# A change to a kernel

A Trainium2 kernel in Tile. Each change is traced through the code before it is run; then its result is given, and at the end why.

## The inputs

From the reference program:

~~~python
D_MODEL = 1024
BATCH = 1
SEQ = 128
DEPTH = 2
DEC_BATCH = 1
DEC_SEQ = 512
PAST_LEN = 128
GRID_W = 64
N_AB = (DEPTH + 1) // 2
N_C = DEPTH // 2
MLA_HEADS = 8
QK_NOPE_DIM = 64
QK_ROPE_DIM = 32
V_HEAD_DIM = 64
Q_LORA_RANK = 384
KV_LORA_RANK = 256
ROPE_BASE = 10000.0
ROPE_AXIS_DIM = QK_ROPE_DIM // 2
Q_BLOCK = 128
ATTN_SCALE = (QK_NOPE_DIM + QK_ROPE_DIM) ** -0.5
GMLP_GROUPS = 8
GMLP_CHUNK = 128
GMLP_WIDTH = D_MODEL // 2
GMLP_GROUP_DIM = GMLP_WIDTH // GMLP_GROUPS
QA_END = Q_LORA_RANK
KVA_END = QA_END + KV_LORA_RANK
KPE_END = KVA_END + QK_ROPE_DIM
IN_AB = KPE_END + 2 * GMLP_WIDTH
MIX_AB = MLA_HEADS * V_HEAD_DIM + GMLP_WIDTH
POOL_WINDOWS = (2, 4, 8, 16)
POOL_GROUP_DIM = D_MODEL // len(POOL_WINDOWS)
D_FF = 4 * D_MODEL
N_MOD = 6
EPS = 1e-6
kernel_name = 'hybrid_mla_gmlp_pool_diffusion_step'
_first_inputs = setup_inputs
_narrow_inputs = setup_inputs
~~~

The reference program's inputs, by name, type and shape:

~~~text
x_prompt: float32 [1, 128, 1024]
x_sample: float32 [1, 512, 1024]
cache_ckv: float32 [1, 1, 128, 256]
cache_kpe: float32 [1, 1, 128, 32]
c: float32 [1, 1024]
c_ctx: float32 [1024]
w_mod: float32 [2, 1024, 6144]
b_mod: float32 [2, 6144]
norm1_g: float32 [2, 1024]
norm2_g: float32 [2, 1024]
w_in_ab: float32 [1, 1024, 1696]
q_a_g: float32 [1, 384]
kv_a_g: float32 [1, 256]
w_q_b: float32 [1, 384, 768]
w_kv_b: float32 [1, 256, 1024]
gmlp_v_g: float32 [1, 512]
w_spatial: float32 [1, 8, 128, 128]
b_spatial: float32 [1, 8, 128]
w_out_ab: float32 [1, 1024, 1024]
w_pool: float32 [1, 4, 256, 256]
pool_scale: float32 [1, 1024]
w_ff1: float32 [2, 1024, 4096]
w_ff2: float32 [2, 4096, 1024]
final_g: float32 [1024]
~~~

## The kernel

This version passes the check below. Parts that the changes do not touch are left out, as marked.

~~~python
from contextlib import ExitStack
import numpy as np
import concourse.bass as bass
import concourse.tile as tile
from concourse import mybir
from concourse._compat import with_exitstack
from concourse.masks import make_identity
F32 = mybir.dt.float32
F32R = mybir.dt.float32r
AF = mybir.ActivationFunctionType
ALU = mybir.AluOpType
AX = mybir.AxisListType
PSUM = bass.MemoryType.PSUM
DRAM = bass.MemoryType.DRAM
D = 1024
KD = D // 128
NS, NP = 512, 128
T = NS + NP
NT = T // 128
NH = 8
NOPE, ROPE, VD = 64, 32, 64
# ... lines 22 to 28 left out
EPS = 1e-6
SCALE = float((NOPE + ROPE) ** -0.5)
PAD = 8
HW = 340
RAWB = 5
POOL_AT = 5
# ... lines 35 to 40 stand in the diff
def segs(c):
    out = []
    if c[0] < NS:
        out.append((c[0], min(c[1], NS), 0))
    if c[1] > NS:
        out.append((max(c[0], NS), c[1], 1))
# ... lines 47 to 50 left out
class Background:
    def __init__(self):
        self.q = []
    def add(self, g):
        self.q.append(g)
    def step(self, n=1):
        while n > 0 and self.q:
# ... lines 58 to 61 left out
            except StopIteration:
                self.q.pop(0)
# ... lines 64 to 66 left out
class Weights:
    def __init__(self, nc, raw):
        self.nc, self.raw = nc, raw
        self.items, self.loaded, self.done = [], 0, 0
        self.raw_live, self.raw_cap, self.tiles, self.live, self.cap = 0, RAWB, {}, 0, 0
        self.raws = {}
        self.slots = None
        self.caps = {}
# ... lines 75 to 80 stand in the diff
    def loads(self):
        while self.loaded < len(self.items):
            key, loads, size, use = self.items[self.loaded]
            self.raw_cap = self.caps.get(key, self.raw_cap)
            if self.raw_live + len(loads) > self.raw_cap:
                return
            ts = []
            for src, shape in loads:
                t = self.raw.tile([128, 1024], F32, tag="raw", name="raw")
# ... lines 90 to 93 left out
                self.nc.sync.dma_start(out=v, in_=src)
                ts.append(t)
# ... lines 96 to 98 left out
    def pump(self, n=1):
        if self.skip:
            self.skip = False
            return
        while n > 0 and self.done < len(self.items):
            key, loads, size, use = self.items[self.done]
            own = self.own.get(key)
            if use is None and own is None and self.live >= self.cap or key == self.hold:
                return
            self.loads()
            if self.done not in self.raws:
                return
            ts = self.raws.pop(self.done)
            if use is None:
                if own is None:
                    w = self.slots.tile([128, 2, 1024], F32R, tag="w", name="w")
                    self.live += 1
                else:
# ... lines 117 to 123 stand in the diff
                rest = None
            else:
                rest = use(ts)
            self.done += 1
            for f in self.later:
                f[0] -= 1
            self.flush(0)
            if rest:
                self.skip = False
                d = self.done
                self.pump()
                rest()
                self.skip = self.done > d
            self.used(len(loads))
            n -= 1
# ... lines 139 to 146 left out
    def need(self, key):
        while key not in self.tiles:
            self.skip = False
            d = self.done
            self.pump(1)
            assert self.done > d, (key, self.items[self.done][0], self.live)
        return self.tiles[key]
    def free(self, key):
        del self.tiles[key]
        self.live -= key not in self.own
@with_exitstack
def body(ctx, tc, a):
    nc = tc.nc
    mm = nc.tensor.matmul
    act = nc.scalar.activation
    vec = nc.vector
    enter = ctx.enter_context
    enter(tc.manual_schedule())
    def pool(name, bufs, side=None, space=None):
        kw = {"reuse_waits": "tile"}
        if side:
            kw["side"] = side
        if space is not None:
            kw["space"] = space
        s = ExitStack()
        p = s.enter_context(tc.tile_pool(name=name, bufs=bufs, **kw))
        return p, s
    const, s_const = pool("const", 1)
    hp, s_hp = pool("hp", 16)
    xp, s_xp = pool("xp", 2)
    rawp, s_raw = pool("rawp", RAWB)
    sc, s_sc = pool("sc", 5)
    dr, s_dr = pool("dr", 1, space=DRAM)
    psa, s_psa = pool("psa", 1, space=PSUM)
    st = Weights(nc, rawp)
    bg = Background()
    def hl(hi, lo, src):
        act(out=hi, in_=src, func=AF.Copy)
        vec.tensor_tensor(out=lo, in0=src, in1=hi.bitcast(F32), op=ALU.subtract)
    NV = a["vecs"].shape[1]
    vecs = const.tile([128, NV], F32, name="vecs")
    cvec = const.tile([128, KD, 2], F32, name="cvec")
    nc.scalar.dma_start(out=cvec, in_=a["cvec"])
    nc.scalar.dma_start(out=vecs, in_=a["vecs"])
    ident = const.tile([128, 128], F32, name="ident")
    make_identity(nc, ident)
    ones = const.tile([128, 1], F32, name="ones")
    nc.gpsimd.memset(ones, 1.0)
    eps = const.tile([128, 1], F32, name="eps")
    nc.gpsimd.memset(eps, EPS)
# ... lines 197 to 205 left out
    sl = const.tile([128, KD, 2], F32, name="sl")
    act(out=sl, in_=cvec, func=AF.Exp, scale=-1.0)
    vec.tensor_scalar(out=sl, in0=sl, scalar1=1.0, scalar2=None, op0=ALU.add)
    vec.reciprocal(sl, sl)
    cs = const.tile([128, KD, 32], F32, name="cs")
    nc.gpsimd.memset(cs, 0.0)
    vec.tensor_tensor(out=cs[:, :, 0:2], in0=cvec, in1=sl, op=ALU.mult)
    modc = {}
    mod_ps = {}
    def mod_use(l, g, k):
        def use(ts):
            if k == 0:
                mod_ps[l, g] = psa.tile([128, 512], F32, tag="mod", name="mod_ps")
            ps = mod_ps[l, g]
            for j in range(4):
                mm(
# ... lines 222 to 226 left out
                    tile_position=(0, 32 * j),
# ... lines 228 to 231 left out
    def mod_end(l, g):
        ps = mod_ps.pop((l, g))
        row = sc.tile([128, 512], F32, tag="modrow", name="modrow", bufs=1)
        vec.tensor_copy(row, ps)
        pt = psa.tile([128, 4, 4, 32], F32, tag="mod", name="mod_pt")
        for i in range(4):
            nc.tensor.transpose(
                pt[:, i, :, :].rearrange("p j c -> p (j c)"), row[:, i * 128:(i + 1) * 128], ident
            )
        m = const.tile([128, 4, 4, 2], F32, name=f"mod{l}{g}")
        b = V["b_mod", l][:, 16 * g:16 * g + 16].rearrange("p (j i) -> p j i", j=4)
        for c in range(2):
            vec.tensor_tensor(
                out=m[:, :, :, c], in0=pt[:, :, :, c].rearrange("p i j -> p j i"), in1=b, op=ALU.add
# ... lines 246 to 249 left out
    def mod_done(l, j, m):
        modc[l, j] = m
        if j == 1 or j == 4:
            gain = V["n1" if j == 1 else "n2", l]
            s = const.tile([128, 8, 2], F32, name=f"s{l}{j}")
# ... lines 255 to 259 left out
        if l == 1 and j == 2:
            gp = const.tile([128, 8, 2], F32, name="gp")
            vec.tensor_tensor(
                out=gp, in0=m, in1=V["pool_scale"].unsqueeze(2).to_broadcast([128, 8, 2]), op=ALU.mult
            )
            vec.tensor_scalar(out=gp[:, 0:2], in0=gp[:, 0:2], scalar1=0.5, scalar2=None, op0=ALU.mult)
            modc[l, j, "p"] = gp
    sel = const.tile([128, 2], F32, name="sel")
# ... lines 268 to 273 stand in the diff
    rows0 = {}
    def mod0_rows(ts, f):
        half = slice(256 * (f % 2), 256 * (f % 2) + 256)
        ps = mod0_ps[:, half]
        for h in range(2):
            for j in range(4):
                mm(
# ... lines 281 to 285 left out
                    tile_position=(0, 32 * j),
                )
        rows0[f] = mod0_row[:, half]
        vec.tensor_copy(rows0[f], ps)
    def mod0_cols(f, p):
        row = rows0.pop(f)
        for i in range(2):
            mm(p[:, 2 * i:2 * i + 2], lhsT=row[:, tok(i)], rhs=sel, start=True, stop=True)
# ... lines 294 to 300 left out
    def add_mod(l, g, ks=range(KD)):
        for k in ks:
            w = a["w_mod"][l, k * 128:(k + 1) * 128, :]
            st.add(
                ("mod", l, g, k),
# ... lines 306 to 311 left out
    def vmod_use(l, j, k):
        def use(ts):
            if k == 0:
                mod_ps[l, j] = [rawp.tile([128, 1024], F32, tag="raw", name=f"acc{c}") for c in range(2)]
            acc, raw = mod_ps[l, j], ts[0]
            w = [cs[:, k, c:c + 1] for c in range(2)]
            if k == 0:
                vec.tensor_scalar(out=acc[0], in0=raw, scalar1=w[0], scalar2=None, op0=ALU.mult)
            else:
                vec.scalar_tensor_tensor(out=acc[0], in0=raw, scalar=w[0], in1=acc[0], op0=ALU.mult, op1=ALU.add)
            if k == KD - 1:
                st.later += [[VM_LAG[0], lambda: vmod_sum(l, j)], [VM_LAG[1], lambda: vmod_end(l, j)]]
            def rest():
                act(out=raw if k else acc[1], in_=raw, func=AF.Copy, scale=w[1])
                if k:
                    nc.gpsimd.tensor_tensor(out=acc[1], in0=acc[1], in1=raw, op=ALU.add)
            return rest
        return use
    def vmod_sum(l, j):
        acc = mod_ps.pop((l, j))
        ps = psa.tile([128, 512], F32, tag="mod", name="mod_ps")
        for q in range(4):
            mm(
                ps[32 * q:32 * q + 32, :], lhsT=one, rhs=acc[q % 2][:, 512 * (q // 2):512 * (q // 2) + 512],
                start=True, stop=True, tile_position=(0, 32 * q),
            )
        row = sc.tile([128, 512], F32, tag="modrow", name="modrow", bufs=1)
        vec.tensor_copy(row, ps)
        mod_ps[l, j] = row
    def vmod_end(l, j):
        row = mod_ps.pop((l, j))
        pt = psa.tile([128, 4, 4, 32], F32, tag="mod", name="vmod_pt")
        for i in range(4):
            nc.tensor.transpose(pt[:, i, :, :].rearrange("p q n -> p (q n)"), row[:, tok(i)], ident)
        m = const.tile([128, 8, 2], F32, name=f"mod{l}{j}")
        for h in range(2):
            b = V["b_mod", l][:, 8 * j + 4 * h:8 * j + 4 * h + 4]
            vec.tensor_tensor(
                out=m[:, 4 * h:4 * h + 4, :], in0=pt[:, :, 2 * h:2 * h + 2, 0],
# ... lines 351 to 353 left out
    def vmods(l):
        for j in range(6):
            for k in range(KD):
                w = a["w_mod"][l, k * 128:(k + 1) * 128, j * 1024:(j + 1) * 1024]
                yield ("mod", l, j, k), [(w, (1024,))], 0, vmod_use(l, j, k)
            yield None
    def tok(t):
        return slice(t * 128, (t + 1) * 128)
    def rows(w, k0, nk, c0, n):
        return w[k0 * 128:(k0 + nk) * 128, c0:c0 + n].rearrange("(k p) n -> p k n", p=128)
# ... lines 364 to 373 left out
    for nm, c0 in (("v", 1184), ("u", 672)):
        for k in range(0, KD, 2):
            st.add((nm, k), [(rows(w_in, k, 2, c0, GW), (2, GW))], 1024)
    for k in range(3):
        st.add(("wq", k), [(a["w_qx"][k * 128:(k + 1) * 128, :], (1024,))], 1024)
    st.add(("ws",), [(a["w_sp"], (1024,))], 1024)
    for k in range(2):
        st.add(("wkv", k), [(a["w_kvx"][k * 128:(k + 1) * 128, :], (1024,))], 1024)
    add_mod(0, 1)
    add_mod(0, 2)
    st.hold = ("mod", 0, 1, 0)
# ... lines 385 to 399 left out
    for l in range(2):
        add_w1(l, 0)
        vm = vmods(1)
        for b in range(1, NFB + 1):
            n0 = len(st.items)
# ... lines 405 to 407 left out
            if l == 0:
                ws, st.items[n0:] = st.items[n0:], []
                for i, w in enumerate(ws):
                    st.items.append(w)
                    v = next(vm, None) if VM_AT[0] <= 8 * b + i < VM_AT[1] else None
                    if v:
                        st.items.append(v)
                        st.caps.setdefault(v[0], RAWB - 2)
    def new_x():
        hs = [xp.tile([128, 4, T], F32, tag="X", name=f"x{i}") for i in range(2)]
        return [hs[k // 4][:, k % 4, :] for k in range(KD)], hs
    x, xh = new_x()
# ... lines 420 to 426 stand in the diff
    junk = tq.rearrange("p a t -> p (a t)")[:, 0:1024]
    xr = right.tile([128, KD, T], F32, tag="vn", name="xr")
    xts = xr.rearrange("p k t -> p (k t)").rearrange("p (t n) -> p t n", t=NT)
    for t in range(NT):
        xt = xts[:, t, :]
        nc.sync.dma_start(out=xt, in_=a["x"][tok(t), :])
        act(out=junk, in_=xt, func=AF.Square, accum_out=ssx[:, t:t + 1])
        for q in range(2):
            pt = psp.tile([128, 4, 128], F32, tag="z", name="xt_ps")
            for i in range(4):
                nc.tensor.transpose(pt[:, i, :], xt[:, tok(4 * q + i)], ident)
            vec.tensor_copy(xh[q][:, :, tok(t)], pt)
    st.loads()
    def rsqrt_cols(ss, n, dim, nm, scale=1.0):
        y, t, v = (sc.tile([128, 8], F32, tag="m", name=nm + i, bufs=10)[:, 0:n] for i in "ytv")
        vec.tensor_scalar(out=v, in0=ss, scalar1=1.0 / dim, scalar2=EPS, op0=ALU.mult, op1=ALU.add)
        act(out=y, in_=v, func=AF.Sqrt)
        vec.reciprocal(y, y)
        vec.tensor_tensor(out=t, in0=y, in1=v, op=ALU.mult)
        vec.scalar_tensor_tensor(out=t, in0=t, scalar=-0.5, in1=y, op0=ALU.mult, op1=ALU.mult)
        vec.scalar_tensor_tensor(out=y, in0=t, scalar=1.5, in1=y, op0=ALU.add, op1=ALU.mult)
        if scale != 1.0:
            vec.tensor_scalar(out=y, in0=y, scalar1=scale, scalar2=None, op0=ALU.mult)
        return y
    def subtiles(c):
        n = c[1] - c[0]
        out = [(o, 0) for o in range(0, n - 127, 128)]
        if n % 128:
            out.append((n - 128, 128 - n % 128))
        return out
    def spread(R, y, c):
        for j, (o, skip) in enumerate(subtiles(c)):
            mm(
# ... lines 460 to 462 left out
    class Norm:
        n_made = 0
        def __init__(self, x, c, eng=None):
# ... lines 466 to 469 left out
            self.seen, self.last = 0, []
            self.nm = f"nrm{Norm.n_made}"
            self.psum = lambda: psa.tile([128, 512], F32, tag="a", name="R_ps")
        def new(self, nm):
            return sc.tile([128, 332], F32, tag="n", name=nm)[:, 0:self.n]
        def square(self, k):
            if self.pairs is None:
                q = self.new("sq")
            else:
                if self.seen % 2 == 0:
                    self.pairs.append(new_hc("sq").bitcast(F32))
# ... lines 481 to 486 left out
            elif self.seen < KD - 1:
                self.wait.append(q)
                if self.eng is nc.gpsimd:
                    self.add()
            else:
                self.last.append(q)
# ... lines 493 to 496 left out
        def rest(self):
# ... lines 498 to 501 left out
            for j, (o, _) in enumerate(sub):
                for i, q in enumerate([self.acc] + self.last):
                    mm(cols[:, j:j + 1], lhsT=q[:, o:o + 128], rhs=ones, start=(i == 0), stop=(i == 2))
# ... lines 505 to 513 left out
    def norm_h(N, s, sh, H):
# ... lines 515 to 517 left out
        for k in range(KD + 1):
            if k < KD:
                t = N.new("ht")
                ts.append(t)
                H.append(new_hc(f"h{k}"))
                for c0, c1, m in segs(c):
                    v = slice(c0 - c[0], c1 - c[0])
                    vec.scalar_tensor_tensor(
                        out=t[:, v], in0=x[k][:, c0:c1], scalar=s[:, k, m:m + 1], in1=N.R[:, v],
# ... lines 527 to 529 left out
            if k:
                for c0, c1, m in segs(c):
                    v = slice(c0 - c[0], c1 - c[0])
                    vec.scalar_tensor_tensor(
                        out=H[k - 1][:, 1, v], in0=ts[k - 1][:, v], scalar=sh[:, k - 1, m:m + 1],
                        in1=H[k - 1][:, 0, v].bitcast(F32), op0=ALU.add, op1=ALU.subtract,
# ... lines 536 to 541 stand in the diff
    C0 = ((0, 332), (332, T))
    vec.tensor_reduce(
        out=sel, in_=ident.rearrange("p (j q) -> p q j", j=4)[:, 0:2, :], op=ALU.add, axis=AX.X
    )
    vec.tensor_scalar(out=b1, in0=V["b_mod", 0][:, 8:16], scalar1=1.0, scalar2=None, op0=ALU.add)
    rx = rsqrt_cols(ssx, NT, D, "rx")
    Rx = psa.tile([128, 512], F32, tag="a", name="Rx_ps")
    spread(Rx, rx, (0, NS))
    misc = psp.tile([128, 512], F32, tag="z", name="misc_ps")
    spread(misc[:, 0:NP], rx[:, 4:], (NS, T))
    H = [(new_h(f"hh{k}"), new_h(f"hl{k}")) for k in range(KD)]
    s, sh = modc[0, 1, "s"], modc[0, 0]
    def first_h(k):
        for c0, c1, m, R in ((0, NS, 0, Rx), (NS, T, 1, misc[:, 0:NP])):
            hi, lo = (t[:, c0:c1] for t in H[k])
            xv, b = xr[:, k, c0:c1], sh[:, k, m:m + 1]
            vec.scalar_tensor_tensor(
                out=xv, in0=x[k][:, c0:c1], scalar=s[:, k, m:m + 1], in1=R, op0=ALU.mult, op1=ALU.mult
            )
            act(out=hi, in_=xv, func=AF.Identity, bias=b)
# ... lines 562 to 564 left out
    def low(k, m):
        c0, c1 = (0, NS) if m == 0 else (NS, T)
        vec.scalar_tensor_tensor(
            out=H[k][1][:, c0:c1], in0=xr[:, k, c0:c1], scalar=sh[:, k, m:m + 1],
            in1=H[k][0][:, c0:c1].bitcast(F32), op0=ALU.add, op1=ALU.subtract,
        )
    def mm3(ps, st_, mv, first, last):
        mm(ps, lhsT=st_[0], rhs=mv[0], start=first, stop=False)
        mm(ps, lhsT=st_[0], rhs=mv[1], start=False, stop=False)
        mm(ps, lhsT=st_[1], rhs=mv[0], start=False, stop=last)
    def z_block(nm, items, n, pre=None):
        ps = [psp.tile([128, 512], F32, tag="z", name=f"{nm}_ps") for _ in range(NT)]
        for k0, nk in items:
            w = st.need((nm, k0))
            for k in range(k0, k0 + nk):
# ... lines 580 to 582 left out
                for t in range(NT):
                    mm3(
                        ps[t][:, 0:n],
                        (H[k][0][:, tok(t)], H[k][1][:, tok(t)]),
# ... lines 587 to 593 left out
            if k0 != items[-1][0]:
                st.pump(2)
        return ps
    gkv = right.tile([128, RKV], F32, name="gkv")
    kcs = right.tile([128, 2, NS // 128, ROPE], F32, name="kcs")
    kpe = right.tile([128, 6, ROPE], F32, name="kpe")
    ps_kv = [psp.tile([128, 512], F32, tag="z", name="kv_ps") for _ in range(NT)]
    def kv_step(k):
# ... lines 602 to 605 left out
        for t in range(NT):
            mm3(
                ps_kv[t][:, 0:n],
                (H[k][0][:, tok(t)], H[k][1][:, tok(t)]),
# ... lines 610 to 615 left out
    st.pump(2)
    for f in range(KD + KV_LAG):
        if f < KD:
            if f < KD - 1:
                while f + 1 not in rows0:
                    st.pump()
# ... lines 622 to 625 left out
        if f + 1 in KV_AT:
            st.pump()
# ... lines 628 to 651 left out
        vec.tensor_tensor(out=rot[:, 0], in0=kpe[:, 1:5, :], in1=kcs[:, 0], op=ALU.mult)
# ... lines 653 to 657 left out
        vec.tensor_tensor(out=kpe[:, 1:5, :], in0=rot[:, 0], in1=rot[:, 1], op=ALU.add)
# ... lines 659 to 674 left out
    def ckv_post():
        for j in range(6):
# ... lines 677 to 679 left out
            hi = ckvT[0][:, :, tok(j)]
            act(out=hi, in_=p, func=AF.Copy)
            vec.tensor_tensor(out=ckvT[1][:, :, tok(j)], in0=p, in1=hi.bitcast(F32), op=ALU.subtract)
# ... lines 683 to 685 left out
    qaT = [right.tile([128, 3, T], F32R, name=f"qaT{i}") for i in range(2)]
    ps_qa = {(m, c): psp.tile([128, 512], F32, tag="z", name="qa_ps") for m in range(3) for c in C0}
    for k0 in range(0, KD, 2):
        w = st.need(("qa", k0))
        for k in (k0, k0 + 1):
            o = (k - k0) * RQ
            for m in range(3):
                for c in C0:
# ... lines 694 to 703 left out
        if k0 < KD - 2:
            st.pump(2)
    bg.drain()
    ug = [xp.tile([128, NT, GW], F32, tag="X", name=f"ug{i}") for i in range(2)]
    ssq = ug[0].rearrange("p t n -> p (t n)")[:, 0:T]
    qs = ug[1].rearrange("p t n -> p (t n)")[:, 0:3 * T].rearrange("p (m n) -> p m n", m=3)
    for m in range(3):
        for c in C0:
            dst, p = qs[:, m, c[0]:c[1]], ps_qa[m, c][:, 0:c[1] - c[0]]
            if c is C0[0]:
                act(out=dst, in_=p, func=AF.Copy)
            else:
                vec.tensor_copy(dst, p)
    def qa_post():
        for m in range(3):
            g = V["q_a_g"][:, m:m + 1]
            act(out=qaT[0][:, m, :], in_=qs[:, m, :], func=AF.Copy, scale=g)
# ... lines 721 to 725 left out
            vec.scalar_tensor_tensor(
                out=qaT[1][:, m, :], in0=qs[:, m, :], scalar=g, in1=qaT[0][:, m, :].bitcast(F32),
                op0=ALU.mult, op1=ALU.subtract,
# ... lines 729 to 731 left out
        p = psa.tile([128, 512], F32, tag="a", name="ssq_ps")
        for t in range(NT):
            mm(p[:, t:t + 1], lhsT=ssq[:, tok(t)], rhs=ones, start=True, stop=True)
        rq = rsqrt_cols(p[:, 0:NT], NT, RQ, "rq", SCALE)
        yield "stop"
        for c, j0 in (((0, NS), 0), ((NS, T), 4)):
            R = psa.tile([128, 512], F32, tag="a", name="Rq_ps")[:, 0:c[1] - c[0]]
# ... lines 739 to 747 left out
    ssv = const.tile([128, NT], F32, name="ssv")
    vn = right.tile([128, 2, NT, GW], F32R, tag="vn", name="vn")
    for t in range(NT):
        act(out=ug[1][:, t, :], in_=ps_v[t], func=AF.Gelu_apprx_tanh)
    def v_post():
        for t in range(NT):
            junk = sc.tile([128, 512], F32, tag="modrow", name="junk5", bufs=1)
# ... lines 755 to 760 left out
            vec.scalar_tensor_tensor(out=v, in0=v, scalar=rv_[:, t:t + 1], in1=gv, op0=ALU.mult, op1=ALU.mult)
            hl(vn[:, 0, t, :], vn[:, 1, t, :], v)
            yield
    bg.add(v_post())
    ps_u = z_block("u", [(k, 2) for k in range(0, KD, 2)], GW)
    for t in range(NT):
# ... lines 767 to 777 stand in the diff
        for c in C0:
            n = c[1] - c[0]
            p = psp.tile([128, 512], F32, tag="z", name="q_ps")[:, 0:n]
            for k in range(3):
                w = st.need(("wq", k))
                mm3(
                    p,
                    (w[:, 0, tok(h)], w[:, 1, tok(h)]),
                    (qaT[0][:, k, c[0]:c[1]], qaT[1][:, k, c[0]:c[1]]),
                    k == 0,
                    k == 2,
                )
# ... lines 790 to 796 stand in the diff
    for k in range(3):
        st.free(("wq", k))
    bg.drain()
    ws = st.need(("ws",))
    for g in range(8):
        p = psp.tile([128, NT, 64], F32, tag="z", name="gm_ps")
        mm3(
            p,
            (ws[:, 0, tok(g)], ws[:, 1, tok(g)]),
# ... lines 806 to 808 left out
        )
        u = ug[0][:, :, g * 64:(g + 1) * 64]
        vec.scalar_tensor_tensor(out=u, in0=p, scalar=V["b_s"][:, g:g + 1], in1=u, op0=ALU.add, op1=ALU.mult)
    st.free(("ws",))
    wkv = [st.need(("wkv", k)) for k in range(2)]
    s_wk.close()
    s_r1.close()
    kvp, s_kv = pool("kvp", 1)
    kT = [kvp.tile([128, NH, NKEY], F32R, name=f"kT{i}") for i in range(2)]
    vv = kvp.tile([128, 6, NH, 2, VD], F32R, name="vv")
    for i in range(2):
        ev = kT[i].rearrange("p (a b) n -> p a b n", b=2)
        nc.gpsimd.dma_start(
            out=ev[64:128, :, 0, :], in_=ckvT[i][64:128, 2, :].unsqueeze(1).to_broadcast([64, NH // 2, NKEY])
        )
        nc.gpsimd.dma_start(
            out=ev[0:64, :, 1, :], in_=ckvT[i][0:64, 2, :].unsqueeze(1).to_broadcast([64, NH // 2, NKEY])
        )
    for hp_ in range(NH // 2):
        for c0 in (0, 384):
            p = psp.tile([128, 512], F32, tag="z", name="kT_ps")[:, 0:384]
            for k in range(2):
                mm3(
                    p,
                    (wkv[k][:, 0, tok(hp_)], wkv[k][:, 1, tok(hp_)]),
                    (ckvT[0][:, k, c0:c0 + 384], ckvT[1][:, k, c0:c0 + 384]),
# ... lines 835 to 847 stand in the diff
            mm3(
                p,
                (ckvT[0][:, k, tok(j)], ckvT[1][:, k, tok(j)]),
                (wkv[k][:, 0, 512:1024], wkv[k][:, 1, 512:1024]),
                k == 0,
                k == 1,
# ... lines 854 to 876 stand in the diff
            return
        ps = ps_s.tile([128, 2, 512], F32, tag="s", name="s_ps")
        if kind == "s":
            for x0 in range(2):
                mm3(
                    ps[:, x0, 0:320],
                    (Q[h][0][:, tok(t)], Q[h][1][:, tok(t)]),
                    (kT[0][:, h, x0 * 320:(x0 + 1) * 320], kT[1][:, h, x0 * 320:(x0 + 1) * 320]),
                    True,
                    True,
                )
        else:
            for e in range(2):
                mm3(
                    ps[:, 0, e * 128:(e + 1) * 128],
                    (Q[2 * h + e][0][:, NS:T], Q[2 * h + e][1][:, NS:T]),
                    (kT[0][:, 2 * h + e, PAST + NS:NKEY], kT[1][:, 2 * h + e, PAST + NS:NKEY]),
                    True,
                    True,
                )
        cell[i] = ps
    def maxima(i):
        kind, h, t = steps[i]
        if kind == "g":
            return
        ps = cell[i]
        m = sc.tile([128, 8], F32, tag="m", name="m", bufs=10)
        if kind == "s":
            v = ps[:, :, 0:320]
            vec.tensor_reduce(out=m[:, 0:1], in_=v, op=ALU.max, axis=AX.XY, negate=True)
        else:
            v = ps[:, 0, 0:256].rearrange("p (e n) -> p e n", e=2)
            vec.tensor_reduce(out=m[:, 0:2], in_=v, op=ALU.max, axis=AX.X, negate=True)
        cell[i] = (v, m)
    def exps(i):
        kind, h, t = steps[i]
# ... lines 913 to 919 stand in the diff
                accum_out=m[:, 2:3],
            )
        else:
            for e in range(2):
                act(
                    out=P[:, e * 128:(e + 1) * 128], in_=v[:, e, :], func=AF.Exp, bias=m[:, e:e + 1],
                    accum_out=m[:, 2 + e:3 + e],
                )
        cell[i] = (P, m)
    def scale(i):
        kind, h, t = steps[i]
        if kind == "g":
            return
        P, m = cell[i]
        n = 1 if kind == "s" else 2
        w = 640 if kind == "s" else 128
        vec.reciprocal(m[:, 4:4 + n], m[:, 2:2 + n])
        for e in range(n):
            Pe = P[:, e * w:(e + 1) * w]
            nc.gpsimd.tensor_scalar(
                out=Pe, in0=Pe, scalar1=m[:, 4 + e:5 + e], scalar2=1.0, op0=ALU.mult, op1=ALU.mult
            )
    def out_tiles(p_):
# ... lines 943 to 972 stand in the diff
            late = []
            for src, c0, c1 in ((pt, 0, 384), (p2, 384, T)):
                for ci, c in enumerate(C0):
                    a0, a1 = max(c0, c[0]), min(c1, c[1])
                    if a0 < a1:
                        hi, lo = (G[h][ci][:, i_, a0 - c[0]:a1 - c[0]] for i_ in range(2))
                        late.append((hi, lo, src[:, a0 - c0:a1 - c0]))
# ... lines 980 to 1080 stand in the diff
    def residual(ps, d, c, gate, col=None):
        for c0, c1, m in segs(c):
            xv = x[d][:, c0:c1]
            p0 = col(c0) if col else c0 - c[0]
            vec.scalar_tensor_tensor(
                out=xv, in0=ps[:, p0:p0 + c1 - c0], scalar=gate[:, d, m:m + 1], in1=xv, op0=ALU.mult, op1=ALU.add
# ... lines 1087 to 1090 left out
    H = [[], []]
    for ci, c in enumerate(C0):
        n = c[1] - c[0]
        N = Norm(x, c)
        for d0, nd in ((0, 6), (6, 2)) if ci == 0 else ((d, 1) for d in range(KD)):
            pss = [bank("wo_ps", n) for _ in range(nd)]
            for j, k in enumerate(wo_k):
                w = st.need(("wo", k))
                for d in range(d0, d0 + nd):
                    mm3(
                        pss[d - d0],
                        (w[:, 0, tok(d)], w[:, 1, tok(d)]),
# ... lines 1103 to 1113 left out
            if ci and d0 >= 3:
                st.pump()
        bg.add(norm_h(N, modc[0, 4, "s"], modc[0, 3], H[ci]))
        bg.step()
    def mlp(l, C, H, lead, CL, per_d, per_c, mid, tick=None):
        A = {}
        def up(b, f, ci, tick=None):
            n = C[ci][1] - C[ci][0]
            ps = bank("up_ps", n)
            for k in range(KD):
                if k == 4 and tick:
                    tick()
                key = ("w1", l, b, k)
                o = f * 128
                if key not in W1:
                    key, o = ("w1", l, b, k - 1), o + 512
                w = st.need(key)
# ... lines 1131 to 1138 left out
        def square_relu(b, f, pss):
            if (b, f) not in A:
                A[b, f] = fa.tile([128, 2, T], F32R, tag="aa", name="aa")
            aa = A[b, f]
            r = fr.tile([128, 2, 352], F32, tag="r", name="r").rearrange("p a n -> p (a n)")
# ... lines 1144 to 1148 left out
            lo, hi = C[pss[0][0]][0], C[pss[-1][0]][1]
            act(out=aa[:, 0, lo:hi], in_=r[:, lo:hi], func=AF.Copy)
            vec.tensor_tensor(
                out=aa[:, 1, lo:hi], in0=r[:, lo:hi], in1=aa[:, 0, lo:hi].bitcast(F32), op=ALU.subtract
            )
        def down(b, d, c, ps=None, last=True):
            first = ps is None
            if first:
                ps = bank("dn_ps", c[1] - c[0])
            for k in range(FB):
                w = st.need(("w2", l, b, k))
                mm3(
                    ps,
                    (w[:, 0, tok(d)], w[:, 1, tok(d)]),
                    (A[b, k][:, 0, c[0]:c[1]], A[b, k][:, 1, c[0]:c[1]]),
                    first and k == 0,
                    last and k == FB - 1,
# ... lines 1166 to 1173 left out
        for ci in range(2):
# ... lines 1175 to 1243 left out
    def pool_h(ci):
# ... lines 1245 to 1247 left out
        for g in G_ORDER:
            for k in (2 * g, 2 * g + 1):
                t = N.new("pt")
                vec.tensor_tensor(out=t, in0=x[k][:, c[0]:c[1]], in1=N.R, op=ALU.mult)
                for c0, c1, m in segs(c):
                    v = slice(c0 - c[0], c1 - c[0])
                    p0 = pcol(ci, c0)
                    act(
                        out=hg[ci, g][:, k % 2, p0:p0 + c1 - c0], in_=t[:, v], func=AF.Identity,
                        scale=s[:, k, m:m + 1], bias=sh[:, k, m:m + 1],
# ... lines 1258 to 1274 left out
                own = [rawp.tile([128, 1024], F32, tag="raw", name=f"win{j}") for j in range(2)]
# ... lines 1276 to 1288 left out
    def pool_diff(ci, g):
        c = C1[ci]
        W = 2 << g
        src = cell.pop(("win", g)) if g else None
# ... lines 1293 to 1306 left out
        vec.scalar_tensor_tensor(out=dif, in0=src, scalar=1.0 / W, in1=hv, op0=ALU.mult, op1=ALU.subtract)
        for e, n, at_ in ((0, 1, 0), (1, 2, NS - PAD), (3, 1, T - PAD)):
            if c[0] <= at_ < c[1]:
                v0 = pcol(ci, at_) - p0
                d_, s_, h_ = (
# ... lines 1312 to 1330 left out
        y = rawp.tile([128, D], F32, tag="raw", name="y")
        ss = sc.tile([128, 8], F32, tag="m", name="ssy", bufs=10)
        ps = []
# ... lines 1334 to 1340 left out
        vec.tensor_tensor(out=ss[:, 2:3], in0=ss[:, 0:1], in1=ss[:, 1:2], op=ALU.add)
# ... lines 1342 to 1348 left out
    def final(c):
        if c[0] == 0:
            fg = rawp.tile([128, D], F32, tag="raw", name="fg")
            nc.sync.dma_start(out=fg, in_=a["final_g"].to_broadcast([128, D]))
            cell["fg"] = fg
        for t in range(c[0] // 128, c[1] // 128):
            bg.add(final_tile(t, cell["fg"]))
        if c[1] == T:
            bg.drain()
    def pool_mm(ci, N):
# ... lines 1359 to 1361 left out
        for g in G_ORDER[1:] + G_ORDER[:1]:
            for m in range(2):
                ps = bank("pool_ps", L)
                for k in range(2):
                    mm(
                        ps, lhsT=wp[g][:, k, tok(m)], rhs=PDs[ci, g][:, k, :],
                        start=(k == 0), stop=(k == 1),
                    )
                residual(ps, 2 * g + m, c, modc[1, 2, "p"], lambda c0: pcol(ci, c0) - p0)
# ... lines 1371 to 1373 left out
    def load_wp():
        src = a["w_pool"].rearrange("g (k p) n -> p g k n", p=128)
        for g in G_ORDER[1:] + G_ORDER[:1]:
            wp[g] = new_hc(f"wp{g}").bitcast(F32).rearrange("p a n -> p (a n)")[:, 0:512]
            wp[g] = wp[g].rearrange("p (k n) -> p k n", k=2)
            nc.sync.dma_start(out=wp[g], in_=src[:, g])
    def tick0(c):
        if c == C0[1]:
            bg.step(3)
    def per_d0(c, d):
        if d == 0:
            norms[c] = Norm(x, c)
            if c == C0[1]:
                norms[c].pairs = []
        norms[c].square(d)
        if c == C0[1]:
# ... lines 1390 to 1394 left out
    def per_c0(c):
        if c == C0[0]:
# ... lines 1397 to 1401 left out
    mlp(0, C0, H, FB, C0, per_d0, per_c0, None, tick0)
    H = [[], []]
    N[1] = Norm(x, C1[1], vec)
    norms[C0[1]].psum = lambda: bank("R_ps", 512)
# ... lines 1406 to 1410 left out
    st.raw_cap = RAWB
    st.caps["w1", 1, 1, 2] = RAWB - 2
    go(g0, 2)
    next_h()
    st.pump(2)
# ... lines 1416 to 1418 left out
    st.pump(2)
    go(g0)
    go(g1)
    st.lo = nc.gpsimd
    for _ in range(4):
        go(g0)
        st.pump()
    st.lo = vec
    run_gen(g0)
    bg.add(g1)
    def mid1(i):
        if i == 3:
            bg.drain()
            st.raw_cap = RAWB
            st.loads()
        if i == MID_AT:
# ... lines 1435 to 1441 stand in the diff
def _tables():
    f = np.float32
    t = np.arange(NS)
    inv = (f(10000.0) ** (-np.arange(0, 16, 2, dtype=f) / f(16))).astype(f)
    ang = np.stack([(t // 64).astype(f)[:, None] * inv, (t % 64).astype(f)[:, None] * inv], axis=1)
    cos, sin = np.cos(ang).astype(f), np.sin(ang).astype(f)
    c = np.stack([cos, cos], axis=2).reshape(NS, ROPE)
    s = np.stack([-sin, sin], axis=2).reshape(NS, ROPE)
    kcs = np.stack([c, s]).reshape(2, NS // 128, 128, ROPE).transpose(2, 0, 1, 3)
    tq = np.ones((128, 2, T), f)
    for par, (pe, sw) in enumerate(((64, 96), (0, 32))):
        tq[pe:pe + 32, par, 0:NS] = c.T
        tq[sw:sw + 32, par, 0:NS] = s.T
        tq[sw:sw + 32, par, NS:T] = 0.0
    cnt = np.zeros((4, 4, 8), f)
    for g, w in enumerate((2, 4, 8, 16)):
        for e, n in ((0, NS), (2, NP)):
# ... lines 1459 to 1464 left out
def kernel(**inputs):
    import concourse.bacc as _bacc
    from concourse.bass_utils import run_bass_kernel_spmd as _run
    i = {k: np.asarray(v) for k, v in inputs.items()}
    kcs, tq, cnt = _tables()
    w_q = i["w_q_b"][0].reshape(RQ, NH, NOPE + ROPE)
    nope, pe = w_q[..., :NOPE], w_q[..., NOPE:]
    sw = pe.reshape(RQ, NH, 2, 2, 8)[:, :, :, ::-1].reshape(RQ, NH, ROPE)
    even = np.concatenate([nope, pe, sw], axis=-1)
    odd = np.concatenate([pe, sw, nope], axis=-1)
    w_qx = np.stack([even[:, 0::2], odd[:, 1::2]], axis=2).reshape(RQ, NH * 128)
    w_kv = i["w_kv_b"][0].reshape(RKV, NH, 2, 64).transpose(0, 2, 1, 3).reshape(RKV, 1024)
# ... lines 1477 to 1503 left out
    outs = {"y": (T, D), "new_ckv": (NP, RKV), "new_kpe": (NP, ROPE)}
    nc = _bacc.Bacc("TRN2", target_bir_lowering=False, num_devices=1)
    a = {}
    for n in arrays:
        arrays[n] = np.ascontiguousarray(arrays[n])
        a[n] = nc.dram_tensor(n, arrays[n].shape, mybir.dt.from_np(arrays[n].dtype), kind="ExternalInput").ap()
    for n, shape in outs.items():
        a[n] = nc.dram_tensor(n, shape, F32, kind="ExternalOutput").ap()
# ... lines 1512 to 1515 left out
    return (
        y[NS:].reshape(1, NP, D),
        y[:NS].reshape(1, NS, D),
        r["new_ckv"].reshape(1, 1, NP, RKV),
        r["new_kpe"].reshape(1, 1, NP, ROPE),
    )
~~~

## The check

Each version is built for the chip and then run in the instruction-level simulator with its race detector on. The run must end, and the outputs must be finite and agree with the reference within bounds. A version can fail by a data race, a semaphore race, a deadlock, NaN or inf, wrong values, a read of memory that it has not written, or a refusal by the build. The simulator fills memory that was never written with NaN and refuses most reads of bytes that still belong to an earlier tile. Tile gives a tile its slot at its first write; tiles of one tag take their slots in the order in which the code first writes them, while other ready work may be reordered; a deadlock over slots is found when the kernel is built.

## Change 1, to the kernel above

~~~diff
--- before.py
+++ after.py
@@ -35,6 +35,8 @@
 MID_AT = 5
 VM_LAG = 3, 4
 AHEAD = 4
+SPLIT = 8
+SLOW = "ws", "wkv"
 VM_AT = 11, 64
 KV_LAG = 1
 KV_AT = {0: 0, 2: 3, 5: 6}
@@ -75,6 +77,7 @@
         self.lo = nc.vector
         self.own = {}
         self.hold = None
+        self.slow = ()
         self.later, self.skip = [], False
     def add(self, key, loads, size, use=None):
         self.items.append((key, loads, size, use))
@@ -117,7 +120,8 @@
                     w = own()
                 r = ts[0][:, 0:size]
                 self.nc.scalar.activation(out=w[:, 0, 0:size], in_=r, func=AF.Copy)
-                self.lo.tensor_tensor(
+                lo = self.nc.gpsimd if key[0] in self.slow else self.lo
+                lo.tensor_tensor(
                     out=w[:, 1, 0:size], in0=r, in1=w[:, 0, 0:size].bitcast(F32), op=ALU.subtract
                 )
                 self.tiles[key] = w
@@ -268,6 +272,7 @@
     b1 = const.tile([128, KD], F32, name="b1")
     mod0_ps = psa.tile([128, 512], F32, tag="mod", name="mod0_ps")
     mod0_row = sc.tile([128, 512], F32, tag="modrow", name="mod0_row", bufs=1)
+    dummy = const.tile([128, 1], F32, name="dummy")
     sh0 = const.tile([128, KD, 2], F32, name="sh0")
     s0 = const.tile([128, KD, 2], F32, name="s0")
     modc[0, 0], modc[0, 1, "s"] = sh0, s0
@@ -420,7 +425,7 @@
     psp, s_ps = pool("ps0", 6, space=PSUM)
     right0, s_r0 = pool("right0", 1, side="right")
     right, s_r1 = pool("right1", 1, side="right")
-    act(out=mod0_row[:, 0:1], in_=eps, func=AF.Sqrt)
+    act(out=dummy, in_=eps, func=AF.Sqrt)
     ssx = const.tile([128, NT], F32, name="ssx")
     wkv_t = [right0.tile([128, 2, 1024], F32R, name=f"wkv{k}") for k in range(2)]
     tq = right.tile([128, 2, T], F32, name="tq")
@@ -536,6 +541,7 @@
                     )
                 yield
     wk, s_wk = pool("wk0", 4, side="right")
+    st.slow = SLOW
     st.slots, st.cap = wk, 4
     for k in range(2):
         st.own["wkv", k] = lambda k=k: wkv_t[k]
@@ -767,11 +773,9 @@
         act(out=ug[0][:, t, :], in_=ps_u[t], func=AF.Gelu_apprx_tanh)
     Q, last = [], []
     def late(*now):
-        if last:
-            lo, t, hi = last.pop()
+        for lo, t, hi in last:
             vec.tensor_tensor(out=lo, in0=t, in1=hi.bitcast(F32), op=ALU.subtract)
-        if now:
-            last.append(now)
+        last[:] = now
     for h in range(NH):
         q = (new_h(f"qh{h}"), new_h(f"ql{h}"))
         Q.append(q)
@@ -790,7 +794,7 @@
             t = sc.tile([128, 332], F32, tag="n", name="qt")[:, 0:n]
             vec.tensor_tensor(out=t, in0=p, in1=tq[:, h % 2, c[0]:c[1]], op=ALU.mult)
             act(out=q[0][:, c[0]:c[1]], in_=t, func=AF.Copy)
-            late(q[1][:, c[0]:c[1]], t, q[0][:, c[0]:c[1]])
+            late((q[1][:, c[0]:c[1]], t, q[0][:, c[0]:c[1]]))
         if h % 2:
             st.pump()
     late()
@@ -835,13 +839,13 @@
                     k == 0,
                     k == 1,
                 )
+            now = []
             for e in range(2):
                 r = slice(64 * e, 64 * e + 64)
-                hi = kT[0][r, 2 * hp_ + e, c0:c0 + 384]
+                hi, lo = (t[r, 2 * hp_ + e, c0:c0 + 384] for t in kT)
                 act(out=hi, in_=p[r, :], func=AF.Copy)
-                vec.tensor_tensor(
-                    out=kT[1][r, 2 * hp_ + e, c0:c0 + 384], in0=p[r, :], in1=hi.bitcast(F32), op=ALU.subtract
-                )
+                now.append((lo, p[r, :], hi))
+            late(*now)
     for j in range(6):
         p = psp.tile([128, 512], F32, tag="z", name="v_ps")
         for k in range(2):
@@ -854,23 +858,23 @@
             )
         p = p.rearrange("p (h d) -> p h d", h=NH)
         act(out=vv[:, j, :, 0, :], in_=p, func=AF.Copy)
-        vec.tensor_tensor(
-            out=vv[:, j, :, 1, :], in0=p, in1=vv[:, j, :, 0, :].bitcast(F32), op=ALU.subtract
-        )
+        late((vv[:, j, :, 1, :], p, vv[:, j, :, 0, :]))
+        if j == 0:
+            act(out=dummy, in_=eps, func=AF.Exp)
+    late()
     s_r0.close()
     s_ps.close()
     at, s_at = pool("at", 1, side="right")
     ps_s, s_pss = pool("ps_s", 2, space=PSUM)
     ps_t, s_pst = pool("ps_t", 2, space=PSUM)
-    PTl = at.tile([128, 4, 5, 128], F32R, name="PTl")
+    PTl = [at.tile([128, 4, 5, 128], F32R, name=f"PTl{i}") for i in range(2)]
     PTh = [at.tile([128, 4, 5, 128], F32R, name="PTh0"), xp.tile([128, 4, 5, 128], F32R, tag="X", name="PTh1")]
-    PTp = [at.tile([128, 2, 128], F32R, name=f"PTp{i}") for i in range(2)]
+    PTp = rawp.tile([128, 4, 2, 128], F32R, tag="raw", name="PTp")
     O, G = {}, {}
     cell = {}
     steps = []
     for p_ in range(NH // 2):
-        steps += [("s", 2 * p_, t) for t in range(4)] + [("s", 2 * p_ + 1, t) for t in range(2)]
-        steps += [("p", p_, 0)] + [("s", 2 * p_ + 1, t) for t in range(2, 4)] + [("g", p_, 0)]
+        steps += [("s", 2 * p_ + e, t) for e in range(2) for t in range(4)] + [("p", p_, 0), ("g", p_, 0)]
     def scores(i):
         kind, h, t = steps[i]
         if kind == "g":
@@ -913,7 +917,7 @@
         if kind == "g":
             return
         v, m = cell[i]
-        P = at.tile([128, 5 * 128], F32, tag="P", name="P", bufs=5)
+        P = at.tile([128, 5 * 128], F32, tag="P", name="P", bufs=4)
         if kind == "s":
             act(
                 out=P.rearrange("p (a b) -> p a b", a=2), in_=v, func=AF.Exp, bias=m[:, 0:1],
@@ -943,30 +947,38 @@
         if p_ not in O:
             O[p_] = [new_hc(f"o{p_}{ci}") for ci in range(2)]
         return O[p_]
+    n_t = [0]
+    def t_bank():
+        if st.items[st.done][0] != st.hold:
+            return ps_t.tile([128, 512], F32, tag="t", name="t_ps")
+        n_t[0] += 1
+        if n_t[0] % 3:
+            return ps_t.tile([128, 512], F32, tag="t", name="t_ps")
+        return psa.tile([128, 512], F32, tag="mod", name="t_ps")
     def transposes(i):
         kind, h, t = steps[i]
         todo = []
         if kind == "s":
             P = cell.pop(i)[0]
-            parts = [t_.rearrange("p t j n -> p (t j n)") for t_ in (PTh[h % 2], PTl)]
+            parts = [t_.rearrange("p t j n -> p (t j n)") for t_ in (PTh[h % 2], PTl[h % 2])]
             for j in range(5):
                 b = 5 * t + j
                 if b % 4 == 0:
-                    cell["pt"] = ps_t.tile([128, 512], F32, tag="t", name="t_ps")
+                    cell["pt"] = t_bank()
                 nc.tensor.transpose(cell["pt"][:, tok(b % 4)], P[:, tok(j)], ident)
                 if b % 4 == 3:
                     v = slice((b - 3) * 128, (b + 1) * 128)
                     todo.append((parts[0][:, v], parts[1][:, v], cell["pt"]))
             return todo
-        pt = ps_t.tile([128, 512], F32, tag="t", name="t_ps")
+        pt = t_bank()
         if kind == "p":
             P = cell.pop(i)[0]
             for e in range(2):
                 nc.tensor.transpose(pt[:, tok(e)], P[:, tok(e)], ident)
-            todo.append((PTp[0], PTp[1], pt[:, 0:256].rearrange("p (j n) -> p j n", j=2)))
+            todo.append((PTp[:, 0], PTp[:, 1], pt[:, 0:256].rearrange("p (j n) -> p j n", j=2)))
         else:
             G[h] = [new_hc(f"g{h}{ci}") for ci in range(2)]
-            p2 = ps_t.tile([128, 512], F32, tag="t", name="t_ps")
+            p2 = t_bank()
             for j in range(NT):
                 dst = pt[:, tok(j)] if j < 3 else p2[:, tok(j - 3)]
                 nc.tensor.transpose(dst, ug[0][:, j, h * 128:(h + 1) * 128], ident)
@@ -980,101 +992,94 @@
             cell["late"] = late
         return todo
     events = {}
-    def merge(i, parts):
-        made, hls = [], []
-        def copies():
-            for ps, c0, n, dst, r in parts:
-                t = at.tile([128, 512], F32, tag="ot", name="ot", bufs=3)
-                act(out=t[0:64, 0:n], in_=ps[64:128, :], func=AF.Copy)
-                made.append(t)
-        def sums():
-            for (ps, c0, n, dst, r), t in zip(parts, made):
-                vec.tensor_tensor(out=t[r, 0:n], in0=ps[0:64, :], in1=t[0:64, 0:n], op=ALU.add)
-        def highs():
-            for (ps, c0, n, dst, r), t in zip(parts, made):
-                for ci, c in enumerate(C0):
-                    a0, a1 = max(c0, c[0]), min(c0 + n, c[1])
-                    if a0 < a1:
-                        v = t[r, a0 - c0:a1 - c0]
-                        hi, lo = (dst[ci][r, j, a0 - c[0]:a1 - c[0]] for j in range(2))
-                        act(out=hi, in_=v, func=AF.Copy)
-                        hls.append((v, hi, lo))
-        def lows():
-            for v, hi, lo in hls:
-                nc.gpsimd.tensor_tensor(out=lo, in0=v, in1=hi.bitcast(F32), op=ALU.subtract)
-        for j, f in enumerate((copies, sums, highs, lows)):
-            events.setdefault(i + j, []).append(f)
+    def pair(ps, n, j, p_, a, b, first, last):
+        for e in range(2):
+            h = 2 * p_ + e
+            rhs = (PTh, PTl)[b][e][:, :, j, :] if n == NS else PTp[:, b, e, :]
+            mm(
+                ps[64 * e:64 * e + 64, 0:n], lhsT=vv[:, j, h, a, :], rhs=rhs,
+                start=first, stop=last, tile_position=(0, 64 * e),
+            )
+    def heads_out(p_, ps, t0, n):
+        o = out_tiles(p_)
+        los = []
+        for ci, c in enumerate(C0):
+            a0, a1 = max(t0, c[0]), min(t0 + n, c[1])
+            if a0 < a1:
+                src = ps[:, a0 - t0:a1 - t0]
+                hi, lo = (o[ci][:, j, a0 - c[0]:a1 - c[0]] for j in range(2))
+                act(out=hi, in_=src, func=AF.Copy)
+                los.append((hi, lo, src))
+        return lows_of(los)
+    TERMS = [(a, b, j) for a, b in ((0, 0), (1, 0), (0, 1)) for j in range(5)]
     def values(i, now):
         kind, h, t = steps[i]
-        if kind == "s" and t == 3:
+        if kind == "s" and h % 2 and t == 3:
             ps = psa.tile([128, 512], F32, tag="a", name="o_ps")
-            for n in range(10):
-                mm(
-                    ps, lhsT=vv[:, n % 5, h].rearrange("p a d -> p (a d)"),
-                    rhs=(PTh[h % 2], PTl)[n // 5][:, :, n % 5, :], start=(n == 0), stop=(n == 9),
-                )
-            o = out_tiles(h // 2)
-            r = slice(64 * (h % 2), 64 * (h % 2) + 64)
-            merge(now, [(ps, 0, NS, o, r)])
+            cell["o"] = ps
+            for n, (a, b, j) in enumerate(TERMS[:SPLIT]):
+                pair(ps, NS, j, h // 2, a, b, n == 0, False)
         elif kind == "p":
-            ps = psa.tile([128, 512], F32, tag="a", name="op_ps")
-            o = out_tiles(h)
-            for e in range(2):
-                for n in range(2):
-                    mm(
-                        ps[:, tok(e)], lhsT=vv[:, 5, 2 * h + e].rearrange("p a d -> p (a d)"), rhs=PTp[n][:, e, :],
-                        start=(n == 0), stop=(n == 1),
-                    )
-            merge(now, [(ps[:, tok(e)], NS, NP, o, slice(64 * e, 64 * e + 64)) for e in range(2)])
+            ps = cell.pop("o")
+            for a, b, j in TERMS[SPLIT:]:
+                pair(ps, NS, j, h, a, b, False, (a, b, j) == TERMS[-1])
+            events.setdefault(now, []).append(lambda: heads_out(h, ps, 0, NS))
+        elif kind == "g":
+            ps = psa.tile([128, 512], F32, tag="mod", name="op_ps")
+            for n, (a, b) in enumerate(((0, 0), (1, 0), (0, 1))):
+                pair(ps, NP, 5, h, a, b, n == 0, n == 2)
+            events.setdefault(now, []).append(lambda: heads_out(h, ps, NS, NP))
     def lows_of(todo):
         def f():
             for hi, lo, src in todo:
                 vec.tensor_tensor(out=lo, in0=src, in1=hi.bitcast(F32), op=ALU.subtract)
         return f
     n_st = len(steps)
+    st.raw_cap = RAWB - 1
     st.hold = "wo", 0
     LAG, held = 3, None
-    for i in range(n_st + LAG + 5):
+    for i in range(n_st + LAG + 2):
         todo = []
-        if i < n_st:
-            scores(i)
-        if 0 <= i - LAG < n_st:
-            todo = transposes(i - LAG)
-        st.pump()
-        if 0 <= i - LAG - 1 < n_st:
-            values(i - LAG - 1, i)
-        if 0 <= i - 1 < n_st:
-            scale(i - 1)
-        if i < n_st:
-            maxima(i)
         if held:
             held()
             held = None
+        if i < n_st:
+            scores(i)
+        if i % 3 != 2:
+            st.pump()
+        if 0 <= i - LAG < n_st:
+            todo = transposes(i - LAG)
+        if 0 <= i - LAG - 1 < n_st:
+            values(i - LAG - 1, i)
+        if i < n_st:
+            maxima(i)
+        if 0 <= i - 1 < n_st:
+            scale(i - 1)
+        for hi, lo, src in cell.pop("late", ()):
+            act(out=hi, in_=src, func=AF.Copy)
+            vec.tensor_tensor(out=lo, in0=src, in1=hi.bitcast(F32), op=ALU.subtract)
+        for f in events.pop(i, ()) if i < n_st + LAG else ():
+            f()()
         for hi, lo, src in todo:
             act(out=hi, in_=src, func=AF.Copy)
         if i < n_st:
             exps(i)
-        if LAG <= i < n_st + LAG and steps[i - LAG][0] == "s" and steps[i - LAG][2] == 0:
-            held = lows_of(todo)
-        else:
-            lows_of(todo)()
-        for hi, lo, src in cell.pop("late", ()):
-            act(out=hi, in_=src, func=AF.Copy)
-            vec.tensor_tensor(out=lo, in0=src, in1=hi.bitcast(F32), op=ALU.subtract)
-        for f in events.pop(i, ()):
-            f()
-    assert not events
+        held = lows_of(todo)
     s_pst.close()
     s_pss.close()
     s_at.close()
     s_kv.close()
+    fr, s_fr = pool("fr", 3, side="right")
+    fa, s_fa = pool("fa", 8, side="right")
     fw, s_fw = pool("fw", 8, side="right")
-    fa, s_fa = pool("fa", 8, side="right")
-    fr, s_fr = pool("fr", 3, side="right")
     psm, s_psm = pool("psm", 6, space=PSUM)
-    st.slots, st.cap, st.hold = fw, 8, None
+    st.slots, st.cap, st.hold, st.raw_cap = fw, 8, None, RAWB
     for k in range(4):
         st.own["w1", 0, 0, k] = lambda: fa.tile([128, 2, 512], F32R, tag="aa", name="w1h")
+    for i in sorted(events):
+        st.pump(2)
+        for f in events[i]:
+            f()()
     x, xh = new_x()
     for i in range(2):
         nc.gpsimd.dma_start(out=xh[i], in_=xs[:, 4 * i:4 * i + 4, :])
@@ -1435,7 +1440,7 @@
             pool_mm(1, N[1])
             bg.add(norm_h(N[1], modc[1, 4, "s"], modc[1, 3], H[1]))
     mlp(1, C1, H, 2 * FB, ((0, 384), (384, T)), lambda c, d: bg.step(2), lambda c: final(c), mid1)
-    for s_ in (s_psm, s_fr, s_fa, s_fw, s_psa, s_dr, s_sc, s_raw, s_xp, s_hp, s_const):
+    for s_ in (s_psm, s_fw, s_fa, s_fr, s_psa, s_dr, s_sc, s_raw, s_xp, s_hp, s_const):
         s_.close()
 def _cols(v):
     return np.ascontiguousarray(v.reshape(-1, 128).T)
~~~

### Trace

1. The hunks in order.
- Constants: `SPLIT = 8`, `SLOW`. Weights: `self.slow`; the low-half subtract goes to gpsimd for keys "ws", "wkv".
- `dummy` [128,1] in const replaces `mod0_row[:, 0:1]` as the Sqrt target; an Exp into it is added later.
- `late` takes tuples and keeps a list; kT and vv low halves go through it, one block behind, reading PSUM tag "z".
- Attention pools: `PTl` doubled, `PTp` moved to tag "raw", P bufs 5 to 4, "ot" removed. The steps order becomes eight "s", one "p", one "g" per pair.
- `t_bank` sometimes takes psa tag "mod". `merge` is replaced by `pair`, `heads_out`, `TERMS`. `op_ps` moves from tag "a" to tag "mod".
- Main loop: `raw_cap = RAWB - 1`, pumps only when `i % 3 != 2`, and `held` runs at the top.
- After the loop: pool order fr, fa, fw, leftover events, closing order.

2. gpsimd subtract. Its operands are `w[:, 1, ...]`, `r` (raw) and `w[:, 0, ...]`, all SBUF tiles. The Trainium skill's PSUM page bars GpSimd from PSUM only, so the operands are legal. `st.slow = SLOW` precedes the ws and wkv items being pumped.

3. `dummy`. It is written by act from `eps`, which `nc.gpsimd.memset(eps, EPS)` filled. Nobody reads `dummy`, so no unwritten byte is consumed. `mod0_row` loses only a throwaway write.

4. `late`. In the q loop a call stores one tuple and flushes the previous. `late()` ends the loop with `last` empty. In the kT loop, each of eight blocks queues two entries (e = 0, 1), which the next block flushes; the first v block flushes the last kT pair; `late()` after the loop flushes j = 5. Does a queued entry hold a "z" bank too long? The tag has 6 bufs and the flush comes one block later, before the slot comes round again. `vec.tensor_tensor` reads one PSUM input and one SBUF input, so the one-PSUM-input rule for VectorE holds. `kT[1]` gets 64 partitions of `lo` matching `hi`, the same slices. `s_ps.close()` comes after the flush.

5. SBUF growth in `at`, per partition. The second PTl adds 4·5·128·4 = 10240 bytes. Removed: one P of 2560, three "ot" of 2048 = 6144, two PTp of 1024 = 2048, together 10752. The net change is minus 512 bytes, so no further sum is needed. The PTp tile [128,4,2,128] is 4096 bytes, the size of a raw slot.

6. PTp in tag "raw". Pool "rawp" has 5 slots; `raw_cap` becomes 4, so streamed weights hold at most four. Loads made under cap 5 before this point: the upcoming mod items take two raws each (the matmul row is 4 x 512 columns, two 1024-wide loads), so two queued items make four. A slot for PTp remains when it is first written, around i = 11.

7. Score/value schedule. Steps 0..9 for pair 0: "s" h=0 t=0..3, "s" h=1 t=0..3, p = step 8, g = step 9. Transposes are at i = step + 3, values at step + 4. h=1, t=3 is step 7: values at i = 11, with `TERMS[:8]` started in tag "a" (`cell["o"]`). p at i = 12 adds the remaining seven and stops at `TERMS[-1]`. PTh[0], PTl[0] for pair 1 are first rewritten from step 10, i = 13, after the i = 12 matmuls. `start=first` for e = 0 and e = 1 writes partitions 0-63 and 64-127, different quadrants, so neither first_mm clears the other's bits. Are the low halves present when values run? `held` from i = 10 runs at the top of i = 11, before `values`. That closes it.

8. Events. `heads_out` returns `lows_of(los)`, and `f()()` calls both. n_st = 40; the last g is step 39, values at i = 43, `i < n_st + LAG` fails at 43, and the event is left for the later loop over `sorted(events)`. The loop runs to i = 44, so it is registered. `h` and `ps` are locals of each `values` call, so the closures hold the right ones.

9. Tag "mod" in psa. `psa, s_psa = pool("psa", 1, space=PSUM)`: one slot per tag. Users during attention: the streamed modulation, `op_ps`, and `t_bank`. `mod_use` does `if k == 0: mod_ps[l, g] = psa.tile(..., tag="mod")` and then `ps = mod_ps[l, g]` for each k, so one tile lives from k = 0 through k = 7 and on to `mod_end`, which reads it by `vec.tensor_copy(row, ps)`. Which items are pumped in this loop? After ("wkv", 1) come `add_mod(0, 1)` and `add_mod(0, 2)`, eight items each. `st.hold = ("mod", 0, 1, 0)` kept them all back until `st.hold = "wo", 0` right before the loop. So done starts at (0,1,0).

10. Count pumps. `if i % 3 != 2: st.pump()` fires at i = 0, 1, 3, 4, 6, 7, 9, 10, 12, 13. One pump handles one item; the raws of two items fit in cap 4, so `self.loads()` keeps the next ready. Items: pumps 1-8 (i = 0..10) finish (0,1,0..7); pump 9 at i = 12 runs (0,2,0), taking a new "mod" tile; pump 10 at i = 13 runs (0,2,1).

11. At i = 13, after the pump, `values(9, 13)` has kind "g" and executes `ps = psa.tile([128, 512], F32, tag="mod", name="op_ps")` and `pair(..., first=True)`. Is the slot free? The (0,2) tile still has k = 2..7 matmuls and the `mod_end` copy to come, at pumps from i = 15 to i = 22. The op matmul waits for that tile's release; those releasing matmuls stand behind it on the same TensorE stream, in the order written under `tc.manual_schedule()`. That is a circular wait. Could `t_bank`'s test `st.items[st.done][0] != st.hold` protect it? No: it guards only the transposes; `op_ps` calls psa directly.

12. Can the hidden lines of `mod_use` move this? They could delay `mod_end`, which only lengthens occupation. Escape needs exactly 8 items (or none) done at i = 13; ten pumps do not give that unless a pump is blocked or one returns extra work, which no printed line shows. Pairs 1 to 3 have g at i = 23, 33, 43, after the 16th pump at i = 22, so only pair 0 is hit.

13. Remaining places. fr, fa, fw are opened in reverse and the closing order `s_fw, s_fa, s_fr` matches. The "late" copies of step g run after `held`, with operands from `pt` and `p2`, in order.

14. Weighing. The one fault is the single "mod" slot requested by `op_ps` at i = 13 while the (0,2) modulation sum is open. It does not depend on timing, and the slot cycle is met when the kernel is built. Everything else closes. The forecast is a deadlock over slots; the residual doubt is in the unprinted item loads and the end of `mod_use`.

Verdict before the run: it deadlocks (chance of passing: 10 in 100).

### Result

The version deadlocked.

~~~text
DeadlockException: Deadlock detected!
Tile op_ps_2081 (needed by I-2082, InstMatmult from kernel.py::999) is waiting for a slot of tag 'mod' of pool 'psa' (bufs=1); all of that tag's slots are held by mod_ps_2009.
Tile raw_2130 (needed by I-2131, InstDMACopy from kernel.py::97) is waiting for a slot of tag 'raw' (without tag= or offset=, a tile's tag is its name) of pool 'rawp' (bufs=5); all of that tag's slots are held by PTp_1691, raw_2014, raw_2016, raw_2070, raw_2072.
If the tiles on a line above must be live at the same time, raise bufs= for their tag or give some of them another tag.
  line 1517, in kernel: with tile.TileContext(nc) as tc:
~~~

## Trying a fix

Step 11 found this fault: `op_ps_2081` is the "g" tile and `mod_ps_2009` the open (0,2) sum in the one "mod" slot. The `raw_2130` line likely follows from it, its slots being freed by stuck matmuls. The repair needs a slot free at i = 13; "a" is.

~~~diff
--- before.py
+++ after.py
@@ -1026,5 +1026,5 @@
             events.setdefault(now, []).append(lambda: heads_out(h, ps, 0, NS))
         elif kind == "g":
-            ps = psa.tile([128, 512], F32, tag="mod", name="op_ps")
+            ps = psa.tile([128, 512], F32, tag="a", name="op_ps")
             for n, (a, b) in enumerate(((0, 0), (1, 0), (0, 1))):
                 pair(ps, NP, 5, h, a, b, n == 0, n == 2)
~~~

At i = 12 `o_ps` gets its last matmuls, and its event reads it out in the same iteration. `op_ps` takes "a" at i = 13 and is read there; the next `o_ps` comes at i = 21. The last `op_ps` is read after the loop, before any printed new user of "a". `t_bank` takes "mod" only once the sums are done. The doubt is the unprinted end of `mod_use` and faults hidden behind the deadlock. Chance of passing: 86 in 100.

The patched version was refused by the build.

~~~text
DOES NOT COMPILE: (Matmult: I-1979)Source Kernel "kernel:"File "kernel.py",line 999 [INTERNAL_ERROR] [NCC_IXCG864] ISA check failed
 6# 0x0000562014CCF59B in bin/walrus_driver
[cut]
~~~

### A second try, on top of the first

The run shows the slot deadlock gone; a fault it hid now shows. The build refuses Matmult I-1979 from line 999, the `mm` in `pair`, with "ISA check failed"; the message is cut and names no field. Change 1 added that call: 64-column F32R weights, with `tile_position=(0, 64 * e)`. The Trainium skill's PSUM page says float32r matmuls force col_grp=0xf, all four column strips, so the tile at 64 likely cannot be encoded. The old call used 128 columns and no tile position; `vmod_sum` places column tiles, likely on F32 weights. Both operands must therefore be read as F32. The halves keep their bits, so sums, slices and quadrants stay. Since `o_ps` and `op_ps` both go through `pair`, one place serves; zero-padded 128-column F32R weights would need more SBUF.

~~~diff
--- before.py
+++ after.py
@@ -998,5 +998,5 @@
             rhs = (PTh, PTl)[b][e][:, :, j, :] if n == NS else PTp[:, b, e, :]
             mm(
-                ps[64 * e:64 * e + 64, 0:n], lhsT=vv[:, j, h, a, :], rhs=rhs,
+                ps[64 * e:64 * e + 64, 0:n], lhsT=vv[:, j, h, a, :].bitcast(F32), rhs=rhs.bitcast(F32),
                 start=first, stop=last, tile_position=(0, 64 * e),
             )
~~~

F32 matmuls at column tiles already build in the `mod` sums, and `bitcast(F32)` on strided slices of `vv` is printed, so both operands should pass. Heads 0 and 1 of a pair write partitions 0-63 and 64-127, and no tile or slot count changes. The risks are a 64-column F32 tile at position 64, which no passing line shows, and numeric or race faults that neither build reached. They leave a moderate doubt. Chance of passing: 82 in 100.

The patched version passed the check.

The passing run confirms both patches together: the slots order and the matmuls build, on no chip. No run isolates the F32R column-tile rule, though the second patch alone lifted the refusal. Both faults are cured, not hidden. What is given up is a bank for `op_ps` other than that of `o_ps`, which must now be read first, and F32R operands in `pair`. The second try guessed the dtype of `one`, whose line is left out, and the matmul operands in `mod_use` are left out too.

## Why change 1 failed

Two rules decide the case. For the slot, from the code and the message: under `tc.manual_schedule()`, a request on a one-slot tag deadlocks when the use that would free its slot is written behind it on the same in-order queue, or depends on work that is. For the array, from the Trainium skill's PSUM page: a float32r matmul takes all four column groups. That it therefore cannot be placed at a column tile is inferred; the refusal and the run that passed with F32 operands both fit it.

Before the change the value sums stayed in tag "a", and each F32R matmul there spanned all 128 columns.

On a chip. The build stops while the instructions are being ordered, so no program exists and nothing reaches a chip.

The trace in hindsight. No run contradicts steps 9 to 11, which decided the deadlock. The runs do contradict step 14's "Everything else closes": the deadlock hid a refusal of the `mm` in `pair`. Step 7 looked at its two partition halves for the clearing of bits and did not ask whether an F32R matmul may sit at a column tile.

Step 9 placed the end of the tile's life in `mod_end`, whose call sits in left-out lines, and step 12 rested on no printed pump being blocked. The message settles both as far as the held tile goes. The trace did not foresee the message's line on tag "raw", which follows from the same stall.

Step 12's claim that only pair 0 is hit counted modulation items alone and left out `t_bank`, which hands out "mod" once the next item is `st.hold`. If ("wo", 0) follows the sixteenth item directly (the lines that queue it are left out), the calls at i = 22 make `n_t` 1 and 2, and the first call at i = 23 makes it 3 and takes "mod". `values(19, 23)` then asks for `op_ps` in the same slot, while the ScalarE copy that reads the transposes is written behind the copy in `heads_out` that reads `op_ps`. That is a second circular wait, at pair 1. The patched version's tag "a" removes it too; the build stopped at pair 0, so it was not run.

To carry over. When a tile moves to a one-slot tag shared with a sum that background pumps build up over many steps, count the pumps made before the request and check that the sum is closed, or not begun, at that trip. When a matmul gains a `tile_position`, check its operands' dtype as well as its partitions.
